# A change to a kernel

A Trainium2 kernel in raw Bass. Each change is traced through the code before it is run; then its result is given, and at the end why.

## The inputs

From the reference program:

~~~python
D_MODEL = 1024
BATCH = 1
SEQ = 1024
DEPTH = 1
HEAD_DIM = 64
Q_BLOCK = 128
EPS = 1e-6
A_HEADS = 8
A_W = A_HEADS * HEAD_DIM
B_HEADS = 8
B_W = B_HEADS * HEAD_DIM
B_Q_RANK = 256
B_KV_RANK = 128
IDX_HEADS = 8
IDX_DIM = 32
IDX_TOPK_MAX = 256
C_GROUPS = ((128, 1), (512, 4), (2048, 16))
C_HEADS_PER_GROUP = 4
C_HEADS = C_HEADS_PER_GROUP * len(C_GROUPS)
C_W = C_HEADS * HEAD_DIM
IN_WIDTHS = (A_W, A_W, A_W, A_HEADS, A_W,
             B_Q_RANK, B_KV_RANK, IDX_DIM, IDX_HEADS, B_W,
             C_W, C_W, C_W, C_W,
             D_MODEL, D_MODEL, D_MODEL)
D_IN = sum(IN_WIDTHS)
kernel_name = "hybrid_fox_dsa_dilated_gated"
F32 = jnp.float32
_drawn_inputs = setup_inputs
def setup_inputs(seed: int = 0) -> dict:
    key = jax.random.key(seed)
    ks = jax.random.split(key, 16)
    nrm = lambda k, shape, fan_in: jax.random.normal(k, shape, F32) * (fan_in ** -0.5)
    return {
        "x": jax.random.normal(ks[0], (BATCH, SEQ, D_MODEL), F32),
        "norm_g": 1.0 + 0.05 * jax.random.normal(ks[1], (DEPTH, D_MODEL), F32),
        "w_in": nrm(ks[2], (DEPTH, D_MODEL, D_IN), D_MODEL),
        "b_forget": 1.0 + 0.5 * jax.random.normal(ks[3], (DEPTH, A_HEADS), F32),
        "g_cq": 1.0 + 0.05 * jax.random.normal(ks[4], (DEPTH, B_Q_RANK), F32),
        "w_uq": nrm(ks[5], (DEPTH, B_Q_RANK, B_W), B_Q_RANK),
        "w_uq_idx": nrm(ks[6], (DEPTH, B_Q_RANK, IDX_HEADS * IDX_DIM), B_Q_RANK),
        "g_ckv": 1.0 + 0.05 * jax.random.normal(ks[7], (DEPTH, B_KV_RANK), F32),
        "w_ukv": nrm(ks[8], (DEPTH, B_KV_RANK, 2 * HEAD_DIM), B_KV_RANK),
        "w_a": nrm(ks[9], (DEPTH, A_W, D_MODEL), A_W),
        "w_b": nrm(ks[10], (DEPTH, B_W, D_MODEL), B_W),
        "w_c": nrm(ks[11], (DEPTH, C_W, D_MODEL), C_W),
        "w_o": nrm(ks[12], (DEPTH, D_MODEL, D_MODEL), D_MODEL),
        "final_g": 1.0 + 0.05 * jax.random.normal(ks[13], (D_MODEL,), F32),
    }
def setup_inputs(seed=0):
    import zlib
    import numpy as np
    out = dict(_drawn_inputs(seed))
    spreads = {}
    factors = {'g_ckv': 6.884}
    for name, (base, spread) in spreads.items():
        noise = np.random.default_rng([zlib.crc32(name.encode()), seed]).standard_normal(out[name].shape)
        drawn = base * np.exp(spread * noise) if base else spread * noise
        out[name] = __import__('jax').numpy.asarray(drawn.astype(out[name].dtype))
    for name, factor in factors.items():
        out[name] = (out[name] * factor).astype(out[name].dtype)
    return out
~~~

## The kernel

This version passes the check below. Parts that the changes do not touch are left out, as marked.

~~~python
from contextlib import ExitStack
import numpy as np
import concourse.bass as bass
from concourse import mybir
P = 128
D = 1024
T = 1024
KC = D // P
TB = T // P
HALF = 512
HD = 64
A_HEADS, B_HEADS, C_HEADS, IDX_HEADS = 8, 8, 12, 8
IDX_DIM = 32
TOPK = 256
ROUNDS = TOPK // 8
EPS = 1e-6
SCALE = HD ** -0.5
C_GROUPS = ((128, 1), (512, 4), (2048, 16))
NEG = -1e30
CAUSAL = -1e38
TAKEN = -3e38
SELECT_US = {"c": (0.8, 0.8), "c_merge": (0.6, 0.0), "a": (0.0, 2.5)}
WIDTHS = (("qa", 512), ("ka", 512), ("va", 512), ("fa", 8), ("za", 512), ("cq", 256), ("ckv", 128), ("kidx", 32),
          ("widx", 8), ("zb", 512), ("qc", 768), ("kc", 768), ("vc", 768), ("zc", 768), ("ga", D), ("gb", D), ("gc", D))
COL, at = {}, 0
for _n, _w in WIDTHS:
    COL[_n] = at
    at += _w
D_IN = at
F32, F32R, BF16 = mybir.dt.float32, mybir.dt.float32r, mybir.dt.bfloat16
ALU = mybir.AluOpType
ACTF = mybir.ActivationFunctionType
# ... lines 33 to 39 stand in the diff
def c_slope(h):
# ... lines 41 to 47 stand in the diff
        return b, uses[b] - 1
    def ring():
        count["ring"] += 1
        return use(2 + count["ring"] % 2)
    def nxt(name, n=1):
        count[name] += n
        return count[name] - n
# ... lines 55 to 61 left out
    def tile_pieces(kind, c, src, chunks=KC, **kw):
        u = [use(0), use(1)]
        tiles[kind, c] = u
        def read(th):
            name = kind[0] if kind[0] in "zgw" and len(kind) == 2 else kind
            if name == "z":
                share = ring()
                step("share", br=kw["br"], c=c, th=th, u=share)
                step("z", c=c, u=u, th=th, zn=nxt("z"), share=share, **kw)
                if th:
# ... lines 72 to 77 stand in the diff
            last = base + nk == chunks
            blocks.append(dict(kind=kind, nk=nk, c=c, base=base, last=last, done=u[1]))
            n = len(blocks) - 1
            for th in range(2):
# ... lines 82 to 107 left out
    def softmax_run(units, before, rate):
        n = len(units)
        defer[0] = True
        for s in range(n + 3):
            for f in before.get(s, []):
                f()
            if s < n:
                units[s].update(S=nxt("S"), unit=nxt("unit"))
                units_seen.append(units[s])
                plan.append(("logits", units[s]))
# ... lines 118 to 134 stand in the diff
        units, before = [], {}
        for ch in range(NCH[br]):
            def v_turns(ch=ch):
                flush()
                for half in range(2):
                    tiles["V" + br, ch, half] = ring()
                    step("v_turn", br=br, ch=ch, half=half, use=tiles["V" + br, ch, half])
                fill.extend(qkv(br, ch + 1) if ch + 1 < NCH[br] else after())
            at = len(units)
            before.setdefault(at, []).append(v_turns)
            for hh in range(2):
# ... lines 146 to 150 left out
                for b in range(TB):
                    W = {0: P * min(b + 1, 2), 1: P * (b % 2 + 1), 2: P}[ch // 2] if br == "c" else P * (b + 1)
# ... lines 153 to 174 left out
    for th in range(2):
        for kc in range(KC):
# ... lines 177 to 181 left out
    for name, first, n in (("cq", 0, 2), ("ckv", 2, 1)):
# ... lines 183 to 217 left out
    step("phase", name="a")
    attend("a", lambda: [])
    step("phase", name="b")
    share_turns("a")
# ... lines 222 to 228 stand in the diff
    pump(2)
    share_turns("b")
    flush()
    step("phase", name="o")
# ... lines 233 to 237 left out
    return plan, blocks, dict(unit_of_tp=unit_of_tp, units=units_seen, tiles=tiles, first_wo=first_wo)
def hybrid_layer_kernel(nc, x, norm_g, w_in, b_forget, g_cq, w_uq, w_uq_idx, g_ckv, w_ukv, w_a, w_b, w_c, w_o, final_g,
                        out):
    plan, blocks, info = build_plan()
    tiles, units = info["tiles"], info["units"]
    with ExitStack() as ctx:
        def sb(name, shape, dt=F32, es=ctx):
            return es.enter_context(nc.sbuf_tensor(name, shape, dt))
        def psum(name, cols):
            return ctx.enter_context(nc.psum_tensor(name, [P, cols], F32))
        def sem(name):
            return ctx.enter_context(nc.semaphore(name))
        hs = sb("hs", [P, 2, KC, T], F32R)
        w_raw = sb("w_raw", [P, RAW, 4, P])
        w_hl = sb("w_hl", [P, SPL, 2, 4, P], F32R)
        score = sb("score", [P, P * TB * (TB + 1) // 2])
        rowsT = sb("rowsT", [ROWS, T], F32R)
        sel = sb("sel", [ROWS, A_HEADS, HD], F32R)
# ... lines 256 to 270 stand in the diff
        def at(kib, name, shape, dt=F32):
            with ExitStack() as es:
                if kib:
                    sb(name + "_below", [P, int(kib * 256)], F32, es)
                return sb(name, shape, dt, es)
        xn, junk = at(0, "xn", [P, TB, D]), at(36, "junk", [P, D])
        cq_hl, ckv_hl = at(0, "cq_hl", [P, 2, 2, T], F32R), at(16, "ckv_hl", [P, 2, T], F32R)
        ix_hl = at(52, "ix_hl", [P, 2, 2, IDX_HEADS, 4, IDX_DIM], F32R)
        uq_hl = at(68, "uq_hl", [P, 2, 2, B_HEADS, 2, HD], F32R)
        ukv_hl, kidx_hl = at(84, "ukv_hl", [P, 2, 3, HD], F32R), at(36, "kidx_hl", [P, T], F32R)
        c_raw = [at(k, f"c_raw{n}", [P, T]) for n, k in enumerate((28, 32, 48))]
        c_tmp, small = at(40, "c_tmp", [P, 2, T]), at(86, "small", [P, T])
# ... lines 283 to 297 stand in the diff
        statT, natS = at(24, "statT", [8, 3, T]), at(36, "natS", [P, TB, 3, 2, 4])
        eS, wS, shareN = at(37, "eS", [P, 3, TB, 4]), at(38, "wS", [P, 3, TB, 4]), at(39, "shareN", [P, TB, 3, 4])
        mxS = at(40, "mxS", [P, TB, 4])
        shareC, selC = at(64, "shareC", [ROWS, T], F32R), at(68, "selC", [ROWS, C_HEADS, HD], F32R)
# ... lines 302 to 309 left out
        fg, junk_o = score[:, 0:D], score[:, D:2 * D]
        bank = [psum(f"bank{i}", HALF) for i in range(4)]
        slot = [psum(f"slot{i}", T) for i in range(2)]
        banks8 = [bank[0][:], bank[1][:], bank[2][:], bank[3][:], slot[0][:, 0:HALF], slot[0][:, HALF:T],
# ... lines 314 to 323 stand in the diff
        w_high, w_low, w_used = sem("w_high"), sem("w_low"), sem("w_used")
        bank_full = [sem(f"bank_full{i}") for i in range(4)]
        bank_free = [sem(f"bank_free{i}") for i in range(4)]
        s_full, s_free, logit_ready = sem("s_full"), sem("s_free"), sem("logit_ready")
        high_ready, low_ready = sem("high_ready"), sem("low_ready")
        pool_consts, pool_causal, pool_srow = sem("pool_consts"), sem("pool_causal"), sem("pool_srow")
        ones_ready, ssq_ready, var_ready, sd_ready, xs_ready = (sem(n) for n in
            ("ones_ready", "ssq_ready", "var_ready", "sd_ready", "xs_ready"))
        pw_high, pw_low = sem("pw_high"), sem("pw_low")
# ... lines 333 to 338 stand in the diff
        st_d, st_e, share_ready = sem("st_d"), sem("st_e"), sem("share_ready")
        z_tanh, z_mul, mixed = sem("z_tanh"), sem("z_mul"), sem("mixed")
        kv_in, qb_in = sem("kv_in"), [sem(f"qb_in{i}") for i in range(2)]
        bias_b = sem("bias_b")
        m_high, m_low, o_full, o_free, res_ready = (sem(n) for n in ("m_high", "m_low", "o_full", "o_free", "res_ready"))
        o_ssq, o_var, o_sd, out_ready, stored = (sem(n) for n in ("o_ssq", "o_var", "o_sd", "out_ready", "stored"))
        act_chain, dve_chain = sem("act_chain"), sem("dve_chain")
        ended = {e: sem(f"ended_{e}") for e in ("pe", "act", "dve", "pool")}
        def full(eng, u):
            eng.wait_ge(bank_full[u[0]], u[1] + 1)
        def freed(eng, u):
            eng.wait_ge(bank_free[u[0]], u[1] + 1)
        def claim(pe, u):
            if u[1]:
                pe.wait_ge(bank_free[u[0]], u[1])
# ... lines 354 to 368 left out
        for n, b in enumerate(blocks):
            rows = slice(b.get("base", 0) * P, (b.get("base", 0) + b["nk"]) * P)
# ... lines 371 to 384 left out
        def v_tokens(br, ch, t, b):
            g = ch // 2 if br == "c" else 0
            if g == 1:
                return t.rearrange("q (x r) -> q r x", r=4)[:, b // 2, (b % 2) * P:(b % 2 + 1) * P]
            return t[:, b * P:(b + 1) * P]
# ... lines 390 to 404 left out
        steps = {}
        for kind, a in plan:
# ... lines 407 to 412 left out
        for u in units:
            last_S[u["br"], u["ch"]] = u["S"]
            last_pv[u["br"], u["ch"]] = u["pv"]
            last_unit[u["br"], 2 * u["ch"] + u["hh"]] = u["unit"]
        units_c = [u for u in units if u["br"] == "c"]
        stat_uses = [a["use"] for a in steps["stat_turn"]]
# ... lines 419 to 426 stand in the diff
            with nc.allow_non_contiguous_dma(reason="parameters, one value per partition"):
                sp.dma_start(gn[:], norm_g[0].rearrange("(k p) -> p k", p=P)).then_inc(consts_in, 16)
                sp.dma_start(gq[:, 0:2], g_cq[0].rearrange("(k p) -> p k", p=P)).then_inc(consts_in, 16)
# ... lines 430 to 436 stand in the diff
                         w_uq_idx[0].rearrange("(k p) n -> p k n", p=P)).then_inc(pw_in, 16)
            sp.dma_start(ukv_raw[:].rearrange("p a d -> p (a d)"), w_ukv[0]).then_inc(pw_in, 16)
            for n, (src, _) in enumerate(loads):
                if n >= RAW:
                    sp.wait_ge(w_low, n - RAW + 1)
                for col, ap in src:
                    if col is None:
                        dst = w_raw[:, n % RAW].rearrange("p k c -> p (k c)")
                    else:
                        dst = w_raw[:, n % RAW, 0:blocks[n]["nk"], col:col + ap.shape[2]]
                    sp.dma_start(dst, ap).then_inc(raw_in[n % RAW], 16)
            for b in range(TB):
                sp.wait_ge(out_ready, b + 1)
                sp.dma_start(out[0, b * P:(b + 1) * P, :], xo[b]).then_inc(stored, 16)
            sp.wait_ge(stored, 16 * TB)
        @block.gpsimd
        def _(pool):
            g = nc.gpsimd
            chain = [0]
            def then(ins):
                chain[0] += 1
                ins.then_inc(pool_consts, 1)
                pool.wait_ge(pool_consts, chain[0])
            then(g.memset(ident[:], 0.0))
            then(g.affine_select(ident[:], ident[:], [[-1, P]], ALU.not_equal, 1.0, base=0, channel_multiplier=1))
            then(g.memset(ident_b[:], 0.0))
# ... lines 463 to 472 stand in the diff
                then(g.affine_select(sub, sub, [[-1, HD]], ALU.is_ge, NEG, base=0, channel_multiplier=1))
            for i in range(2):
                m = score_of(i)
                then(g.iota(m, [[1, P * (i + 1)]], base=-P * i, channel_multiplier=-1,
                            allow_small_or_imprecise_dtypes=True))
                then(g.affine_select(m, m, [[-1, P * (i + 1)]], ALU.is_ge, NEG, base=P * i, channel_multiplier=1))
            def load_first_sums(branches):
                for c in range(2):
                    pool.wait_ge(m_stored[c], 16 * (KC // 2) * branches)
                    pool.dma_start(ms[:, c, :], m_dram[c]).then_inc(m_loaded[c], 16)
            k = 0
            for kind, a in plan:
                if kind == "phase":
                    k += 1
                    if a["name"] == "c":
                        pool.wait_ge(kv_spilled, 32)
                        pool.wait_ge(spilled, 16 * B_HEADS)
                        for i in range(2, TB):
                            pool.wait_ge(score_done, i - 1)
                            m = score_of(i)[:, P * i:P * (i + 1)]
                            g.affine_select(m, m, [[-1, P]], ALU.is_ge, CAUSAL, base=0,
                                            channel_multiplier=1).then_inc(pool_causal, 1)
                    if k > 1:
                        phase_end(pool, "pool", k - 1)
                    if a["name"] == "c":
                        g.iota(srow[:], [[1, T]], base=0, channel_multiplier=-1,
# ... lines 499 to 505 stand in the diff
                        pool.dma_start(fg, final_g.rearrange("(o d) -> o d", o=1).to_broadcast([P, D])).then_inc(fg_in, 16)
                        for b in range(TB):
                            pool.dma_start(xo[b], x[0, b * P:(b + 1) * P, :]).then_inc(xo_in, 16)
                            pool.wait_ge(xo_in, 16 * (b + 1))
                elif kind == "rms_sum" and a["name"] == "cq":
                    pool.wait_ge(pw_high, 1)
                    for r in range(2):
                        ins = g.tensor_tensor(uq_hl[:, 1, :, :, r, :], uq_raw[:], uq_hl[:, 0, :, :, r, :].bitcast(F32),
                                          ALU.subtract)
                    ins.then_inc(pw_low, 1)
                    for r in range(4):
                        ins = g.tensor_tensor(ix_hl[:, 1, :, :, r, :], ix_raw[:], ix_hl[:, 0, :, :, r, :].bitcast(F32),
                                          ALU.subtract)
                    ins.then_inc(pw_low, 1)
                    for r, s in ((0, 0), (1, 0), (2, 1)):
                        ins = g.tensor_tensor(ukv_hl[:, 1, r, :], ukv_raw[:, s, :], ukv_hl[:, 0, r, :].bitcast(F32),
# ... lines 522 to 553 left out
        def _(pe):
            def split_product(out_, wh, wl, mh, ml, start, stop):
                pe.matmul(out_, wh, mh, start=start, stop=False)
                pe.matmul(out_, wh, ml, start=False, stop=False)
                return pe.matmul(out_, wl, mh, start=False, stop=stop)
            k = 0
            for kind, a in plan:
# ... lines 561 to 628 left out
                elif kind in ("b_q", "i_q"):
                    w, u, th = (uq_hl if kind == "b_q" else ix_hl), a["u"], a["th"]
                    claim(pe, u)
                    ts = slice(th * HALF, (th + 1) * HALF)
# ... lines 633 to 636 left out
                elif kind == "i_dots":
# ... lines 638 to 642 left out
                    W = (a["i"] + 1) * P
                    for c0 in range(0, W, HALF):
                        c1 = min(W, c0 + HALF)
# ... lines 646 to 664 left out
                elif kind == "logits":
                    br, W = a["br"], a["W"]
                    if br != "b" and a["b"] == 0 and a["hh"] == 0:
                        for w in "qk":
# ... lines 669 to 675 stand in the diff
                    o = slot[a["S"] % 2]
                    if br == "b":
                        q = qb[:, a["h"] % 2, a["b"] * P:(a["b"] + 1) * P]
                        for c0 in range(0, W, HALF):
                            c1 = min(W, c0 + HALF)
                            pe.matmul(o[:, c0:c1], q, khb[:, 0, c0:c1], start=True, stop=False)
                            ins = pe.matmul(o[:, c0:c1], q, khb[:, 1, c0:c1], start=False, stop=True)
# ... lines 683 to 689 stand in the diff
                        elif g == 1:
                            keys = kt[rows, :].rearrange("q (x r) -> q r x", r=4)[:, a["b"] // 2, 0:W]
                        elif g == 2:
                            keys = v_tokens(br, a["ch"], kt[rows, :], a["b"])
                        if br == "c":
                            ins = pe.matmul(o[:, 0:W], q, keys, start=True, stop=True)
# ... lines 696 to 702 stand in the diff
                    pe.wait_ge(s_free, a["S"] + 1)
                    pr = PR[a["br"]][:, a["unit"] % 2]
                    for grp in a["groups"]:
                        claim(pe, grp["use"])
# ... lines 707 to 709 left out
                        ins.then_inc(bank_full[grp["use"][0]], 1)
                elif kind == "pv":
# ... lines 712 to 714 left out
                        freed(pe, tiles["V" + a["br"], a["ch"], 1])
                    claim(pe, a["pv"])
                    n = a["W"] // P
                    first = a["b"] + 1 - n
                    if a["br"] == "c" and a["ch"] // 2 == 1:
                        first = a["b"] // 2 * 2
# ... lines 721 to 730 stand in the diff
                    if a["g"] == 0 and a["half"] == 0:
                        pe.wait_ge(s_free, units_c[-1]["S"] + 1)
                    for j in range(4):
                        b = 4 * a["half"] + j
# ... lines 735 to 789 left out
        def _(act):
# ... lines 791 to 793 left out
            def then(ins):
                chain[0] += 1
                ins.then_inc(act_chain, 1)
                act.wait_ge(act_chain, chain[0])
            def split_high(upto):
                while done[0] < min(upto, len(blocks)):
# ... lines 800 to 803 left out
                    if b["kind"] == "wo":
                        dst = wo_hl[b["half"]][:, 0, b["c"], :]
                        src = w_raw[:, n % RAW].rearrange("p k c -> p (k c)")
                    else:
                        if n >= SPL:
                            block_done(act, n - SPL)
                        dst, src = w_hl[:, n % SPL, 0, 0:b["nk"], :], w_raw[:, n % RAW, 0:b["nk"], :]
                    A(dst, src, ACTF.Copy).then_inc(w_high, 1)
            k = 0
            for kind, a in plan:
                if kind == "phase":
                    k += 1
                    if k > 1:
# ... lines 817 to 824 stand in the diff
                            hb = slice(4 * th, 4 * th + 4)
                            A(rstd[:, 1, hb], rstd[:, 0, hb], ACTF.Sqrt).then_inc(sd_ready, 1)
                        split_high(SPL)
                elif kind == "x_turn":
                    full(act, a["use"])
                    A(hs[:, 0, a["kc"], a["th"] * HALF:(a["th"] + 1) * HALF], bank[a["use"][0]][:], ACTF.Copy,
                      scale=gn[:, a["kc"]:a["kc"] + 1]).then_inc(high_ready, 1)
# ... lines 832 to 834 left out
                elif kind in ("cq", "ckv", "small"):
                    th = a["th"]
                    full(act, a["u"][th])
                    dst = small[:] if kind == "small" else c_raw[a["c"]][:]
                    A(dst[:, th * HALF:(th + 1) * HALF], bank[th][:], ACTF.Copy).then_inc(bank_free[th], 1)
# ... lines 840 to 862 left out
                elif kind == "rms_norm":
                    for c in range(a["n"]):
                        ch = a["first_chunk"] + c
                        act.wait_ge(rms_y, ch + 1)
                        dst = ckv_hl[:, 0, :] if ch == 2 else cq_hl[:, 0, ch, :]
                        for th in range(2):
                            ts = slice(th * HALF, (th + 1) * HALF)
                            A(dst[:, ts], c_raw[ch][:, ts], ACTF.Copy).then_inc(high_ready, 1)
                elif kind == "forget":
# ... lines 872 to 881 left out
                    A(rowsT[0:A_HEADS, :], c_raw[0][0:A_HEADS, :], ACTF.Copy).then_inc(cum_high, 1)
                    A(kidx_hl[0:32, :], small[64:96, :], ACTF.Copy)
                    A(kidx_hl[32:64, :], small[64:96, :], ACTF.Copy)
                    A(kidx_hl[64:128, :], small[64:128, :], ACTF.Copy).then_inc(kidx_high, 1)
                elif kind == "b_k":
                    for th, u in enumerate(a["u"]):
                        full(act, u)
                        A(iq_st[:, 0, th * HALF:(th + 1) * HALF], bank[u[0]][:], ACTF.Copy).then_inc(high_ready, 1)
# ... lines 890 to 896 stand in the diff
                    if kind == "b_q":
                        if h and th == 0:
                            act.wait_ge(spilled, 16 * h)
                        dst, scale = bq_st[:], SCALE * 2.0 ** (h + 1)
                    else:
# ... lines 902 to 905 left out
                        dst, scale = iq_st[:, h % 2, :], 1.0
                    full(act, u)
                    A(dst[:, th * HALF:(th + 1) * HALF], bank[u[0]][:], ACTF.Copy, scale=scale).then_inc(high_ready, 1)
                elif kind == "i_dots":
                    act.wait_ge(s_full, a["S"] + 1)
                    if a["n"] >= 2:
                        act.wait_ge(relu_used, a["n"] - 1)
                    W = (a["i"] + 1) * P
                    A(relu_t[:, a["n"] % 2, 0:W], slot[a["S"] % 2][:, 0:W], ACTF.Relu).then_inc(s_free, 1)
                elif kind in ("qc", "qa", "kc", "ka", "vc", "va"):
                    br, what, th = kind[1], kind[0], a["th"]
                    dst = {"q": Q, "k": K}[what][br][a["c"] % 2] if what != "v" else VT[br]
                    if what == "v" and a["c"] and th == 0:
                        full(act, tiles["V" + br, a["c"] - 1, 1])
# ... lines 920 to 925 stand in the diff
                        src = src.rearrange("p (u c) -> p u c", c=16)
                    A(d, src, ACTF.Copy, scale=SCALE if what == "q" else 1.0).then_inc(bank_free[th], 1)
                elif kind == "v_turn":
                    br = a["br"]
# ... lines 930 to 932 left out
                    A(V[br][a["ch"] % 2][:, 4 * a["half"]:4 * a["half"] + 4, :].rearrange("p b c -> p (b c)"), bank[a["use"][0]][:],
                      ACTF.Copy).then_inc(bank_free[a["use"][0]], 1)
                elif kind == "c_bcast":
                    if a["h"] >= 2:
                        act.wait_ge(logit_ready, last_unit["a", a["h"] - 2] + 1)
                    for th, u in enumerate(a["u"]):
                        full(act, u)
                        A(negc[:, a["h"] % 2, th * HALF:(th + 1) * HALF], bank[u[0]][:], ACTF.Copy,
                          scale=-1.0).then_inc(bank_free[u[0]], 1)
                elif kind == "logits":
                    if a["br"] == "c" and a["b"] == 0:
# ... lines 944 to 950 stand in the diff
                          scale=float(np.float32(c_slope(h)) * np.float32(C_GROUPS[g][1]))).then_inc(bm_ready, 1)
                elif kind == "exp":
                    act.wait_ge(logit_ready, a["unit"] + 1)
                    if a["unit"] >= 2:
                        full(act, units[a["unit"] - 2]["groups"][-1]["use"])
                    mx, dn = stats_of(a)
                    A(PR[a["br"]][:, a["unit"] % 2, 0:a["W"]], slot[a["S"] % 2][:, 0:a["W"]], ACTF.Exp, bias=mx,
# ... lines 958 to 969 stand in the diff
                    y = Y[br][HD * a["hh"]:HD * a["hh"] + HD, ch, :]
                    src = bank[a["pv"][0]][0:HD, 0:P]
                    if br == "c" and ch // 2 == 2:
                        y = y.rearrange("q (u c) -> q c u", c=16)[:, 2 * b:2 * b + 2, :]
# ... lines 974 to 976 left out
                    A(y, src, ACTF.Copy).then_inc(bank_free[a["pv"][0]], 1)
# ... lines 978 to 1041 left out
        def _(dve):
# ... lines 1043 to 1045 left out
            def then(ins):
                chain[0] += 1
                ins.then_inc(dve_chain, 1)
                dve.wait_ge(dve_chain, chain[0])
# ... lines 1050 to 1098 left out
            for kind, a in plan:
                if kind == "phase":
# ... lines 1101 to 1105 left out
                    if a["name"] == "x":
# ... lines 1107 to 1110 left out
                        for th in range(2):
# ... lines 1112 to 1116 left out
                            for i in range(4 * th, 4 * th + 4):
                                v.tensor_scalar(xn[:, i, :], xn[:, i, :], rstd[:, 2, i:i + 1], None,
                                                ALU.mult).then_inc(xs_ready, 1)
# ... lines 1120 to 1127 left out
                        dve.wait_ge(pool_consts, 18)
                elif kind == "x_turn":
                    dve.wait_ge(high_ready, a["hs"] + 1)
                    ts = slice(a["th"] * HALF, (a["th"] + 1) * HALF)
# ... lines 1132 to 1140 stand in the diff
                    select(rate[0])
                elif kind == "rms_sum":
                    width = P * a["n"]
                    for th, u in enumerate(a["u"]):
# ... lines 1145 to 1150 left out
                    for th, u in enumerate(a["u"]):
                        dve.wait_ge(rms_var, n0 + th + 1)
                        dve.sem_inc(bank_free[u[0]], 1)
                elif kind == "rms_norm":
# ... lines 1155 to 1159 left out
                    for c in range(a["n"]):
                        ch = a["first_chunk"] + c
                        hl = ckv_hl if ch == 2 else cq_hl[:, :, ch, :]
                        for th in range(2):
                            ts = slice(th * HALF, (th + 1) * HALF)
                            dve.wait_ge(high_ready, a["hs"] + 2 * c + th + 1)
                            low_of(hl[:, 1, ts], c_raw[ch][:, ts], hl[:, 0, ts])
                elif kind == "forget":
# ... lines 1168 to 1170 left out
                    v.tensor_tensor_scan(c_raw[0][0:A_HEADS, :], mn, c_tmp[0:A_HEADS, 0, :], 0.0, ALU.add,
                                         ALU.subtract).then_inc(cum_ready, 1)
                    dve.wait_ge(cum_high, 1)
                    v.tensor_tensor(rowsT[LOW:LOW + A_HEADS, :], c_raw[0][0:A_HEADS, :], rowsT[0:A_HEADS, :].bitcast(F32),
                                    ALU.subtract).then_inc(cum_low, 1)
                    dve.wait_ge(kidx_high, 1)
                    v.tensor_tensor(kidx_hl[64:128, :], small[64:128, :], kidx_hl[64:128, :].bitcast(F32),
                                    ALU.subtract).then_inc(kidx_low, 1)
                elif kind == "natural":
                    for half, u in enumerate(a["u"]):
                        full(dve, u)
# ... lines 1182 to 1187 stand in the diff
                        dve.wait_ge(high_ready, a["hs"] + th + 1)
                        low_of(iq_st[:, 1, ts], bank[u[0]][:], iq_st[:, 0, ts])
                    for th, u in enumerate(a["u"]):
                        dve.wait_ge(low_ready, a["hs"] + th + 1)
                        dve.sem_inc(bank_free[u[0]], 1)
                elif kind in ("b_q", "i_q"):
                    q_t = bq_st[:] if kind == "b_q" else iq_st[:, a["h"] % 2, :]
                    spans = ((64, 128),) if kind == "b_q" else ((32, 64), (96, 128))
                    scale = SCALE * 2.0 ** (a["h"] + 1) if kind == "b_q" else 1.0
                    th, u = a["th"], a["u"]
                    ts = slice(th * HALF, (th + 1) * HALF)
                    dve.wait_ge(high_ready, a["hs"] + 1)
                    for p0, p1 in spans:
                        ins = v.scalar_tensor_tensor(q_t[p0:p1, ts], bank[u[0]][p0:p1, :], scale,
                                                     q_t[p0:p1, ts].bitcast(F32), ALU.mult, ALU.subtract)
                    ins.then_inc(low_ready, 1)
                    dve.wait_ge(low_ready, a["hs"] + 1)
                    dve.sem_inc(bank_free[u[0]], 1)
                elif kind == "i_dots":
                    W, i = (a["i"] + 1) * P, a["i"]
# ... lines 1208 to 1215 left out
                    if a["h"] == IDX_HEADS - 1:
                        dve.wait_ge(relu_used, a["n"] + 1)
                        dve.sem_inc(score_done, 1)
                elif kind == "logits":
                    dve.wait_ge(s_full, a["S"] + 1)
# ... lines 1221 to 1223 left out
                    if a["br"] == "c":
                        dve.wait_ge(bm_ready, 2 * a["ch"] + a["hh"] + 1)
                    o = slot[a["S"] % 2][:, 0:a["W"]]
                    slope = 2.0 ** (-(a["h"] + 1)) if a["br"] == "b" else 1.0
                    v.tensor_tensor_reduce(o, o, logit_bias(a), -slope, 0.0, ALU.add, ALU.min,
# ... lines 1229 to 1240 stand in the diff
                    nm = [natS[:, :, g, 0, :] for g in range(3)]
                    dn = [natS[:, :, g, 1, :] for g in range(3)]
                    then(v.tensor_tensor(mxS[:], nm[0], nm[1], ALU.min))
                    then(v.tensor_tensor(mxS[:], mxS[:], nm[2], ALU.min))
                    for g in range(3):
                        ins = v.tensor_tensor(eS[:, g], mxS[:], nm[g], ALU.subtract)
# ... lines 1247 to 1256 left out
                elif kind == "share_turn":
                    br, u = a["br"], a["use"]
                    n, rows, ts = C_HEADS if br == "c" else A_HEADS, shares[br], slice(a["half"] * HALF, (a["half"] + 1) * HALF)
# ... lines 1260 to 1266 left out
                elif kind == "z":
                    br, c, th = a["br"], a["c"], a["th"]
                    ts = slice(th * HALF, (th + 1) * HALF)
# ... lines 1270 to 1325 left out
def kernel(**inputs):
# ... lines 1327 to 1332 left out
    for name in _INS:
        a = _np.ascontiguousarray(inputs[name])
        arrays[f"in_{name}_dram"] = a
        args.append(nc.dram_tensor(f"in_{name}_dram", a.shape, _mybir.dt.from_np(a.dtype), kind="ExternalInput").ap())
    for i, (shape, dtype) in enumerate(_OUTS):
        dt = _mybir.dt.from_np(_np.dtype(dtype))
        args.append(nc.dram_tensor(f"out_{i}_dram", shape, dt, kind="ExternalOutput").ap())
# ... lines 1340 to 1342 left out
~~~

## The check

Each version is built for the chip and then run in the instruction-level simulator with its race detector on. The run must end, and the outputs must be finite and agree with the reference within bounds. A version can fail by a data race, a semaphore race, a deadlock, NaN or inf, wrong values, a read of memory that it has not written, or a refusal by the build. The simulator fills memory that was never written with NaN and refuses most reads of bytes that still belong to an earlier tile. The race detector takes semaphore waits and drains, with what follows from them, as order. Queue order serves between TensorE's matmuls and transposes, except in the row-tile case below; on another engine it does not order a compute instruction's write after an earlier compute instruction's read, whatever the distance. It also counts as data races, when nothing orders them, two engines on one PSUM bank and 32-partition quadrant, reads included; two matmuls from different row tiles of one tiling mode into one bank and quadrant; and two Pool instructions in which different Q7 cores both read or both write the same 16 partitions, the cores being counted from each operand's start partition. A wait on an engine's compute instruction covers its earlier compute instructions. Most reads of SBUF or PSUM bytes last written under another tensor's name are refused, padding included.

## Change 1, to the kernel above

~~~diff
--- before.py
+++ after.py
@@ -33,7 +33,7 @@
 AX = mybir.AxisListType
 RAW = 3
 SPL = 3
-PTS = 4
+PTS = {"a": 4, "b": 2, "c": 4}
 LOW = 32
 ROWS = LOW + C_HEADS
 NCH = {"a": 4, "b": 4, "c": 6}
@@ -41,7 +41,7 @@
     return float(np.float32(2.0 ** (-8.0 * (h + 1) / C_HEADS)))
 def build_plan():
     plan, uses, blocks = [], [0] * 4, []
-    count = {"ring": 0, "tp": 0, "hs": 0, "S": 0, "unit": 0, "z": 0}
+    count = {"ring": 0, "tp": 0, "hs": 0, "S": 0, "unit": 0, "z": 0, "bp": 0, "qk": 0}
     tiles, unit_of_tp, units_seen = {}, [], []
     def use(b):
         uses[b] += 1
@@ -72,6 +72,8 @@
                     for t in range(2):
                         step("z_split", c=c, th=t, zn=count["z"] - 2 + t, hs=nxt("hs"), br=kw["br"])
             else:
+                if name in ("qa", "ka"):
+                    kw["n"] = nxt("qk")
                 step(name, c=c, u=u, th=th, **kw)
         for base in range(0, chunks, 4):
             nk = min(4, chunks - base)
@@ -118,17 +120,19 @@
             if 1 <= s <= n:
                 plan.append(("exp", units[s - 1]))
             pump(rate)
-            if s >= 3:
-                units[s - 3]["pv"] = ring()
-                plan.append(("pv", units[s - 3]))
             if 2 <= s <= n + 1:
                 x = units[s - 2]
                 chunks = x["W"] // P
                 x["groups"] = []
                 for c0 in range(0, chunks, 4):
                     x["groups"].append(dict(use=ring(), tp=nxt("tp"), c0=c0, nc=min(4, chunks - c0)))
+                    if x["br"] == "b":
+                        x["groups"][-1]["bp"] = nxt("bp")
                     unit_of_tp.append(x)
                 plan.append(("turn", x))
+            if s >= 3:
+                units[s - 3]["pv"] = ring()
+                plan.append(("pv", units[s - 3]))
             flush_later()
         defer[0] = False
     def attend(br, after):
@@ -222,7 +226,7 @@
     fill.append(merge("a"))
     pump(3)
     softmax_run([dict(br="b", ch=h // 2, hh=h % 2, b=b, W=(b + 1) * P, h=h)
-                 for h in range(B_HEADS) for b in range(TB)], {}, 1.0)
+                 for h in range(B_HEADS) for b in range(TB)], {}, 0.95)
     flush()
     step("phase", name="b_merge")
     fill.append(merge("b"))
@@ -256,15 +260,17 @@
         ident = sb("ident", [P, P])
         ident_b = sb("ident_b", [P, P], BF16)
         tri_b = sb("tri_b", [P, P], BF16)
-        band = sb("band", [P, 2 * P])
-        pairs = sb("pairs", [P, P])
+        with ExitStack() as es:
+            vb_low = sb("vb_low", [P, TB, HD], F32R, es)
+        c_tables = sb("c_tables", [P, 9 * HD])
+        band, pairs = c_tables[:, 0:2 * P], c_tables[:, 2 * P:3 * P]
+        stat = c_tables[:, 3 * P:9 * HD].rearrange("p (g b a h) -> p g b a h", g=3, b=TB, a=2)
         gn = sb("gn", [P, KC])
         gq = sb("gq", [P, 3])
         bf = sb("bf", [A_HEADS, 1])
         wnat = sb("wnat", [P, TB, IDX_HEADS])
         den = wnat
         top8 = sb("top8", [P, 8])
-        stat = sb("stat", [P, 3, TB, 2, 4])
         nmax = sb("nmax", [P, 8])
         ssq = sb("ssq", [P, TB])
         rstd = sb("rstd", [P, 3, TB])
@@ -283,15 +289,17 @@
         uq_raw, ix_raw = at(90, "uq_raw", [P, 2, B_HEADS, HD]), at(94, "ix_raw", [P, 2, IDX_HEADS, IDX_DIM])
         ukv_raw, ones = at(96, "ukv_raw", [P, 2, HD]), at(96.5, "ones", [P, P])
         iq_st, bq_st, relu_t = at(40, "iq_st", [P, 2, T], F32R), at(32, "bq_st", [P, T], F32R), at(86, "relu_t", [P, 2, T])
-        v_st = at(94, "v_st", [P, TB, HD])
+        v_st = at(48, "v_st", [P, 2, TB, HD], F32R)
         Y = {"c": at(0, "yc", [P, 6, T]), "a": at(0, "ya", [P, 4, T]), "b": at(64, "yb", [P, 4, T])}
-        Q = {"c": [at(k, f"qc{k}", [P, T]) for k in (24, 36)], "a": [at(k, f"qa{k}", [P, T]) for k in (80, 16)]}
-        K = {"c": [at(k, f"kc{k}", [P, T]) for k in (28, 40)], "a": [at(k, f"ka{k}", [P, T]) for k in (84, 20)]}
-        V = {"c": [at(k, f"vc{k}", [P, TB, P]) for k in (32, 44)], "a": [at(k, f"va{k}", [P, TB, P]) for k in (88, 24)],
-             "b": at(96, "vb", [P, TB, HD])}
-        VT = {"c": at(48, "vtc", [P, T]), "a": at(92, "vta", [P, T])}
+        Q = {"c": [at(k, f"qc{k}", [P, T]) for k in (24, 36)],
+             "a": [at(k, f"qa{k}", [P, 2, T], F32R) for k in (80, 16)]}
+        K = {"c": [at(k, f"kc{k}", [P, T]) for k in (28, 40)],
+             "a": [at(k, f"ka{k}", [P, 2, T], F32R) for k in (88, 56)]}
+        V = {"c": [at(k, f"vc{k}", [P, TB, P]) for k in (32, 44)], "a": [at(k, f"va{k}", [P, TB, P]) for k in (68, 24)],
+             "b": at(96, "vb", [P, TB, HD], F32R)}
+        VT = {"c": at(48, "vtc", [P, T]), "a": at(72, "vta", [P, T])}
         PR = {"c": at(52, "pc", [P, 2, 2 * P]), "a": at(28, "pa", [P, 2, T]), "b": at(32, "pb", [P, 2, T])}
-        PT = {"c": at(54, "ptc", [P, PTS, 4, P]), "a": at(36, "pta", [P, PTS, 4, P]), "b": at(40, "ptb", [P, PTS, 4, P])}
+        PT = {"c": at(54, "ptc", [P, 4, 4, P]), "a": at(36, "pta", [P, 4, 4, P]), "b": at(40, "ptb", [P, 2, 2, 4, P], F32R)}
         bmc = at(62, "bmc", [P, 2, 2 * P])
         negc, selA = at(44, "negc", [P, 2, T]), at(52, "selA", [ROWS, A_HEADS, P], F32R)
         khb, qb, srow = at(80, "khb", [P, 2, T], F32R), at(88, "qb", [P, 2, T], F32R), at(76, "srow", [P, T])
@@ -314,10 +322,10 @@
                   slot[1][:, 0:HALF], slot[1][:, HALF:T]]
         qb_dram = nc.dram_tensor("qb_scratch", [B_HEADS, P, T], F32R, kind="Internal").ap()
         kb_dram = nc.dram_tensor("kb_scratch", [P, 2, T], F32R, kind="Internal").ap()
-        vb_dram = nc.dram_tensor("vb_scratch", [P, TB, HD], F32, kind="Internal").ap()
+        vb_dram = nc.dram_tensor("vb_scratch", [P, 2, TB, HD], F32R, kind="Internal").ap()
         m_dram = nc.dram_tensor("merged_scratch", [KC, P, T], F32, kind="Internal").ap()
         consts_in, fg_in, xo_in = sem("consts_in"), sem("fg_in"), sem("xo_in")
-        x_in = [sem(f"x_in{i}") for i in range(2)]
+        x_in = [sem(f"x_in{i}") for i in range(TB)]
         m_stored, m_loaded = [sem(f"m_stored{i}") for i in range(2)], [sem(f"m_loaded{i}") for i in range(2)]
         pw_in = sem("pw_in")
         raw_in = [sem(f"raw_in{i}") for i in range(RAW)]
@@ -333,6 +341,8 @@
         rms_sq, rms_var, rms_sd, rms_y = sem("rms_sq"), sem("rms_var"), sem("rms_sd"), sem("rms_y")
         fg_l, cum_ready, kidx_high, kidx_low = sem("fg_l"), sem("cum_ready"), sem("kidx_high"), sem("kidx_low")
         rows_zero, cum_high, cum_low = sem("rows_zero"), sem("cum_high"), sem("cum_low")
+        qk_high = sem("qk_high")
+        vh_ready, ph_ready = sem("vh_ready"), sem("ph_ready")
         kv_spilled, spilled = sem("kv_spilled"), sem("spilled")
         relu_used, score_done = sem("relu_used"), sem("score_done")
         bm_ready, sel_ready = sem("bm_ready"), sem("sel_ready")
@@ -419,8 +429,9 @@
         share_uses = {br: [a["use"] for a in steps["share_turn"] if a["br"] == br] for br in "cab"}
         shares = {"c": shareC, "a": rowsT, "b": rowsT}
         def turned_room(eng, grp):
-            if grp["tp"] >= PTS:
-                full(eng, info["unit_of_tp"][grp["tp"] - PTS]["pv"])
+            pts = PTS[info["unit_of_tp"][grp["tp"]]["br"]]
+            if grp["tp"] >= pts:
+                full(eng, info["unit_of_tp"][grp["tp"] - pts]["pv"])
         block = ctx.enter_context(nc.Block())
         @block.sync
         def _(sp):
@@ -430,7 +441,7 @@
                 sp.dma_start(gq[:, 2:3], g_ckv[0].rearrange("(k p) -> p k", p=P)).then_inc(consts_in, 16)
                 sp.dma_start(bf[:], b_forget[0].rearrange("(h o) -> h o", o=1)).then_inc(consts_in, 16)
             for i in range(TB):
-                sp.dma_start(xn[:, i, :], x[0, i * P:(i + 1) * P, :]).then_inc(x_in[i // 4], 16)
+                sp.dma_start(xn[:, i, :], x[0, i * P:(i + 1) * P, :]).then_inc(x_in[i], 16)
             sp.dma_start(uq_raw[:].rearrange("p k h d -> p k (h d)"),
                          w_uq[0].rearrange("(k p) n -> p k n", p=P)).then_inc(pw_in, 16)
             sp.dma_start(ix_raw[:].rearrange("p k h d -> p k (h d)"),
@@ -463,10 +474,10 @@
             then(g.affine_select(ident_b[:], ident_b[:], [[-1, P]], ALU.not_equal, 1.0, base=0, channel_multiplier=1))
             then(g.memset(tri_b[:], 0.0))
             then(g.affine_select(tri_b[:], tri_b[:], [[-1, P]], ALU.is_ge, NEG, base=0, channel_multiplier=1))
-            then(g.iota(band[:], [[1, 2 * P]], base=-P, channel_multiplier=-1, allow_small_or_imprecise_dtypes=True))
-            then(g.affine_select(band[:], band[:], [[-1, 2 * P]], ALU.is_ge, NEG, base=P, channel_multiplier=1))
-            then(g.affine_select(band[:], band[:], [[1, 2 * P]], ALU.is_ge, NEG, base=0, channel_multiplier=-1))
-            then(g.memset(pairs[:], NEG))
+            then(g.iota(band, [[1, 2 * P]], base=-P, channel_multiplier=-1, allow_small_or_imprecise_dtypes=True))
+            then(g.affine_select(band, band, [[-1, 2 * P]], ALU.is_ge, NEG, base=P, channel_multiplier=1))
+            then(g.affine_select(band, band, [[1, 2 * P]], ALU.is_ge, NEG, base=0, channel_multiplier=-1))
+            then(g.memset(pairs, NEG))
             for a in range(2):
                 sub = pairs[HD * a:HD * a + HD, HD * a:HD * a + HD]
                 then(g.iota(sub, [[1, HD]], base=0, channel_multiplier=-1, allow_small_or_imprecise_dtypes=True))
@@ -499,7 +510,8 @@
                                allow_small_or_imprecise_dtypes=True).then_inc(pool_srow, 1)
                     if a["name"] == "b":
                         pool.dma_start(khb[:], kb_dram).then_inc(kv_in, 16)
-                        pool.dma_start(V["b"][:], vb_dram).then_inc(kv_in, 16)
+                        pool.dma_start(V["b"][:], vb_dram[:, 0]).then_inc(kv_in, 16)
+                        pool.dma_start(vb_low[:], vb_dram[:, 1]).then_inc(kv_in, 16)
                     if a["name"] == "b_merge":
                         load_first_sums(2)
                     if a["name"] == "o":
@@ -669,7 +681,7 @@
                             for u in tiles[w + br, a["ch"]]:
                                 freed(pe, u)
                     if br == "b" and a["b"] == 0:
-                        pe.wait_ge(kv_in, 32)
+                        pe.wait_ge(kv_in, 48)
                         pe.wait_ge(qb_in[a["h"] % 2], 16 * (a["h"] // 2 + 1))
                     if a["S"] >= 2:
                         pe.wait_ge(s_free, a["S"] - 1)
@@ -683,7 +695,8 @@
                     else:
                         rows = slice(HD * a["hh"], HD * a["hh"] + HD)
                         qt, kt = Q[br][a["ch"] % 2], K[br][a["ch"] % 2]
-                        q = v_tokens(br, a["ch"], qt[rows, :], a["b"])
+                        if br == "c":
+                            q = v_tokens(br, a["ch"], qt[rows, :], a["b"])
                         g = a["ch"] // 2 if br == "c" else 0
                         if br == "c" and g == 0:
                             keys = kt[rows, (a["b"] + 1) * P - W:(a["b"] + 1) * P]
@@ -696,7 +709,9 @@
                         else:
                             for c0 in range(0, W, HALF):
                                 c1 = min(W, c0 + HALF)
-                                pe.matmul(o[:, c0:c1], q, kt[rows, c0:c1], start=True, stop=c1 < W)
+                                tq = slice(a["b"] * P, (a["b"] + 1) * P)
+                                split_product(o[:, c0:c1], qt[rows, 0, tq], qt[rows, 1, tq], kt[rows, 0, c0:c1],
+                                              kt[rows, 1, c0:c1], True, c1 < W)
                             ins = pe.matmul(o[:, W - P:W], ident_b[:], tri_b[:], start=False, stop=True)
                     ins.then_inc(s_full, 1)
                 elif kind == "turn":
@@ -721,10 +736,13 @@
                     for grp in a["groups"]:
                         for j in range(grp["nc"]):
                             c = grp["c0"] + j
-                            v = (V["b"][:, c, :] if a["br"] == "b" else
-                                 V[a["br"]][a["ch"] % 2][:, first + c, HD * a["hh"]:HD * a["hh"] + HD])
-                            ins = pe.matmul(bank[a["pv"][0]][0:HD, 0:P], v, PT[a["br"]][:, grp["tp"] % PTS, j, :],
-                                            start=c == 0, stop=c == n - 1)
+                            o, pt = bank[a["pv"][0]][0:HD, 0:P], PT[a["br"]][:, grp["tp"] % PTS[a["br"]]]
+                            if a["br"] == "b":
+                                ins = split_product(o, V["b"][:, c, :], vb_low[:, c, :], pt[:, 0, j, :], pt[:, 1, j, :],
+                                                    c == 0, c == n - 1)
+                            else:
+                                v = V[a["br"]][a["ch"] % 2][:, first + c, HD * a["hh"]:HD * a["hh"] + HD]
+                                ins = pe.matmul(o, v, pt[:, j, :], start=c == 0, stop=c == n - 1)
                     ins.then_inc(bank_full[a["pv"][0]], 1)
                 elif kind == "stat_turn":
                     claim(pe, a["use"])
@@ -817,8 +835,8 @@
                         phase_end(act, "act", k - 1)
                     if a["name"] == "x":
                         for th in range(2):
-                            act.wait_ge(x_in[th], 16 * 4)
                             for i in range(4 * th, 4 * th + 4):
+                                act.wait_ge(x_in[i], 16)
                                 then(A(junk[:], xn[:, i, :], ACTF.Square, accum_out=ssq[:, i:i + 1]))
                             act.sem_inc(ssq_ready, 1)
                             act.wait_ge(var_ready, th + 1)
@@ -890,7 +908,7 @@
                 elif kind == "b_v":
                     u = a["u"][0]
                     full(act, u)
-                    A(v_st[:].rearrange("p b d -> p (b d)"), bank[u[0]][:], ACTF.Copy).then_inc(bank_free[u[0]], 1)
+                    A(v_st[:, 0].rearrange("p b d -> p (b d)"), bank[u[0]][:], ACTF.Copy).then_inc(vh_ready, 1)
                 elif kind in ("b_q", "i_q"):
                     h = a["h"]
                     th, u = a["th"], a["u"]
@@ -920,6 +938,13 @@
                     elif what != "v" and a["c"] >= 2 and th == 0:
                         act.wait_ge(s_full, last_S[br, a["c"] - 2] + 1)
                     full(act, a["u"][th])
+                    if kind in ("qa", "ka"):
+                        if kind == "ka" and a["c"] == 1 and th == 0:
+                            for s in range(2):
+                                act.wait_ge(m_stored[s], 16 * (KC // 2))
+                        A(dst[:, 0, th * HALF:(th + 1) * HALF], bank[th][:], ACTF.Copy,
+                          scale=SCALE if what == "q" else 1.0).then_inc(qk_high, 1)
+                        continue
                     d, src = dst[:, th * HALF:(th + 1) * HALF], bank[th][:]
                     if br == "c" and a["c"] // 2 == 2:
                         d = dst[:].rearrange("p (c u) -> p u c", c=16)[:, 32 * th:32 * th + 32, :]
@@ -944,7 +969,7 @@
                         h, g = 2 * a["ch"] + a["hh"], a["ch"] // 2
                         if h >= 2:
                             act.wait_ge(logit_ready, last_unit["c", h - 2] + 1)
-                        m = band[:] if g < 2 else pairs[:]
+                        m = band if g < 2 else pairs
                         if h == 0:
                             act.wait_ge(pool_consts, 14)
                         A(bmc[:, a["hh"], 0:m.shape[1]], m, ACTF.Copy,
@@ -958,12 +983,16 @@
                       scale=-1.0, accum_out=dn).then_inc(s_free, 1)
                 elif kind == "turn":
                     for grp in a["groups"]:
-                        if grp["tp"] % 2 or a["br"] == "a":
+                        b, n = grp["use"][0], grp["nc"]
+                        if a["br"] != "c" or grp["tp"] % 2:
                             full(act, grp["use"])
                             turned_room(act, grp)
-                            b = grp["use"][0]
-                            A(PT[a["br"]][:, grp["tp"] % PTS, 0:grp["nc"], :].rearrange("p c q -> p (c q)"),
-                              bank[b][:, 0:grp["nc"] * P], ACTF.Copy).then_inc(bank_free[b], 1)
+                        if a["br"] == "b":
+                            A(PT["b"][:, grp["tp"] % 2, 0, 0:n, :].rearrange("p c q -> p (c q)"), bank[b][:, 0:n * P],
+                              ACTF.Copy).then_inc(ph_ready, 1)
+                        elif a["br"] == "a" or grp["tp"] % 2:
+                            A(PT[a["br"]][:, grp["tp"] % 4, 0:n, :].rearrange("p c q -> p (c q)"), bank[b][:, 0:n * P],
+                              ACTF.Copy).then_inc(bank_free[b], 1)
                 elif kind == "pv":
                     br, ch, b = a["br"], a["ch"], a["b"]
                     full(act, a["pv"])
@@ -1132,9 +1161,11 @@
                     b = a["use"][0]
                     v.scalar_tensor_tensor(hs[:, 1, a["kc"], ts], bank[b][:], gn[:, a["kc"]:a["kc"] + 1],
                                            hs[:, 0, a["kc"], ts].bitcast(F32), ALU.mult,
-                                           ALU.subtract).then_inc(low_ready, 1)
-                    dve.wait_ge(low_ready, a["hs"] + 1)
-                    dve.sem_inc(bank_free[b], 1)
+                                           ALU.subtract).then_inc(bank_free[b], 1)
+                    if a["hs"] == 2 * KC - 1:
+                        for x_turn in steps["x_turn"]:
+                            freed(dve, x_turn["use"])
+                        dve.sem_inc(low_ready, 2 * KC)
                 elif kind == "block":
                     if a["th"] == 0:
                         split_low(min(a["n"] + SPL, info["first_wo"]))
@@ -1182,6 +1213,17 @@
                         v.tensor_copy(wnat[:, 4 * half:4 * half + 4, :],
                                       bank[u[0]][:].rearrange("p (j c) -> p j c", j=4)[:, :, 32:32 + IDX_HEADS]
                                       ).then_inc(bank_free[u[0]], 1)
+                elif kind in ("qa", "ka"):
+                    th, ts = a["th"], slice(a["th"] * HALF, (a["th"] + 1) * HALF)
+                    t = (Q if kind == "qa" else K)["a"][a["c"] % 2]
+                    dve.wait_ge(qk_high, a["n"] + 1)
+                    v.scalar_tensor_tensor(t[:, 1, ts], bank[th][:], SCALE if kind == "qa" else 1.0, t[:, 0, ts].bitcast(F32),
+                                           ALU.mult, ALU.subtract).then_inc(bank_free[th], 1)
+                elif kind == "b_v":
+                    dve.wait_ge(vh_ready, 1)
+                    b = a["u"][0][0]
+                    v.tensor_tensor(v_st[:, 1].rearrange("p b d -> p (b d)"), bank[b][:],
+                                    v_st[:, 0].bitcast(F32).rearrange("p b d -> p (b d)"), ALU.subtract).then_inc(bank_free[b], 1)
                 elif kind == "b_k":
                     for th, u in enumerate(a["u"]):
                         ts = slice(th * HALF, (th + 1) * HALF)
@@ -1229,12 +1271,16 @@
                                            stats_of(a)[0]).then_inc(logit_ready, 1)
                 elif kind == "turn":
                     for grp in a["groups"]:
-                        if grp["tp"] % 2 == 0 and a["br"] != "a":
+                        b, n = grp["use"][0], grp["nc"]
+                        if a["br"] == "b":
+                            dve.wait_ge(ph_ready, grp["bp"] + 1)
+                            hi, lo = (PT["b"][:, grp["tp"] % 2, part, 0:n, :].rearrange("p c q -> p (c q)") for part in range(2))
+                            v.tensor_tensor(lo, bank[b][:, 0:n * P], hi.bitcast(F32), ALU.subtract).then_inc(bank_free[b], 1)
+                        elif a["br"] == "c" and grp["tp"] % 2 == 0:
                             full(dve, grp["use"])
                             turned_room(dve, grp)
-                            b = grp["use"][0]
-                            v.tensor_copy(PT[a["br"]][:, grp["tp"] % PTS, 0:grp["nc"], :].rearrange("p c q -> p (c q)"),
-                                          bank[b][:, 0:grp["nc"] * P]).then_inc(bank_free[b], 1)
+                            v.tensor_copy(PT["c"][:, grp["tp"] % 4, 0:n, :].rearrange("p c q -> p (c q)"),
+                                          bank[b][:, 0:n * P]).then_inc(bank_free[b], 1)
                     select(rate[1])
                 elif kind == "stat_back":
                     freed(dve, a["use"])
~~~

### Trace

1. Hunks in diff order.
   - `PTS` becomes a dict: a 4, b 2, c 4. Counters `bp` and `qk` are added, and `qa`/`ka` steps carry `n`.
   - `softmax_run`: the turn of unit s-2 now precedes the pv of unit s-3 in the plan, and `bp` is numbered. The b pump rate becomes 0.95.
   - SBUF: `vb_low` overlays a new `c_tables` (band, pairs, stat). `v_st`, Q/K/V/VT of a, `vb` and PT move, grow or change dtype.
   - `vb_dram` doubles. `x_in` gets 8 semaphores. `qk_high`, `vh_ready` and `ph_ready` are new.
   - `turned_room` uses the per-branch depth. The x loads and ACT squares use one semaphore per tile.
   - Pool issues a third `kv_in` DMA, and PE waits 48. The a logits and the b pv become split products.
   - ACT writes high parts for b_v, qa/ka and the b turns; DVE writes the low parts and frees the banks.
   - x_turn: the DVE op frees the bank, and `low_ready` rises by 16 once at the end.

2. Overlay. `vb_low` is 8*64*4 = 2048 bytes. `c_tables` is 576*4 = 2304 bytes, equal to the old 1024+512+768. `stat` takes 192 elements = 3*8*2*4, so its rearrange fits. Could `vb_low` overwrite live tables? Its load sits in phase "b", after `phase_end(pool, ...)`; band and pairs are read by `m = band if g < 2 else pairs` for c. `stat` is turned for c by `stat_turn`. The body of `stats_of` for a and b is left out. No printed line reads the overwritten bytes in b.

3. kv_in. The three DMAs are `khb`, `V["b"]` and `vb_low`, 3*16 = 48, matched by `pe.wait_ge(kv_in, 48)`. Only the full total means all have landed, which is what is waited on. The source `vb_dram[:, 0]` is [P, TB, HD] F32R, the same dtype as the destination.

4. v_st at 48 KiB, 4 KiB long, ends at 52 where `ix_hl` starts. It shares bytes with `c_raw[2]`. Is ckv still being read when ACT writes `v_st[:, 0]`? ACT does `full(act, u)` on the b_v product, which consumes `ckv_hl`, whose low part is made from `c_raw[2]`. The PE wait is in left-out lines; the data dependence needs it. On the other side, `VT["c"]` is at 48 too, and ACT waits `kv_spilled, 32` in left-out lines of `i_q` before it writes there. DVE waits `vh_ready` 1, with one b_v step of 512 columns, then frees the bank, so a spill that waits on that bank sees both halves.

5. Branch a layout: Q 80-88 and 16-24, K 88-96 and 56-64, V 68-72 and 24-28, VT 72-76, PR 28-36, PT 36-44, negc 44-52, selA 52-56. These are disjoint among themselves. K[1] has an explicit wait for `m_stored` 64 on both slots before its first write. The buffers of lines 302 to 309 are not printed, so VT at 72 stays a small open point.

6. qa/ka counts. `n` runs 0, 1, 2, ... in read order, ACT increments `qk_high` once per step, and DVE waits `n + 1`. DVE then increments `bank_free[th]` once, replacing ACT's increment. PE's `freed` on those tiles therefore covers high and low. Scale is 64**-0.5 = 0.125, exact for both. The DVE op has one PSUM tensor and one SBUF tensor, legal by the Trainium skill's PSUM page.

7. x_turn. `bank_free` rises on completion of the DVE op, which waited for `high_ready`, so ACT's read is finished. At hs 15, DVE waits for all 16 frees and adds 16 to `low_ready`, the total that 16 single increments gave. `x_in[i]` receives 16 once and is waited at 16. Both close.

8. Transposed buffers in b. PT b holds 2*2*4*128*4 = 8192 bytes, 40-48 KiB, two slots by `tp % 2`. High goes by ACT after `full` and `turned_room`; low goes by DVE after `ph_ready >= bp + 1`, and DVE alone frees the bank. Reuse of a slot needs the pv of the unit that owned `tp - 2`. Where does that pv stand in the plan now?

9. Short rows first. Let unit u of head 0 have b = u. For b = 0..3 each unit has one group. At s = u + 2 the plan holds turn(u), then pv(u-1). The slot for tp t was last owned by unit u-2, whose pv came one s earlier, so PE can already have done it.

10. Middle trip, b = 4: W = 640, 5 chunks, groups g0 and g1. With base tp t (ignoring the constant carried in), unit 3 has t-1 and unit 2 has t-2. g0 needs pv(2), which is done. g1 needs pv(3), which follows turn(4) on PE. Ring banks are handed out by `use(2 + count["ring"] % 2)`: g0 takes X, g1 takes Y, pv(3) takes X. pv(3) claims X after g0 is copied, and g0 waits only for pv(2). This trip goes through.

11. Next trip, b = 5, W = 768, groups t+2 and t+3. `unit_of_tp[t]` and `unit_of_tp[t+1]` are both unit 4. The plan at this s is logits, exp, pump, turn(5), pv(4). The groups and the pv draw rings consecutively, with no pump between: g0 on X', g1 on Y', pv(4) on X' again.

12. Following the engines: PE transposes g0 into X' and g1 into Y', then reaches pv(4) and `claim(pe, a["pv"])`, which waits `bank_free[X'] >= u[1]`, a count that includes g0's release. That release comes from DVE's low subtraction, which waits `ph_ready` for g0. ACT's copy of g0 stands behind `turned_room(act, grp)`, that is `full` on pv(4)'s bank use. Only the last matmul of pv(4) increments that.

13. Could something break the ring? A third ring bank does not exist: `2 + ... % 2` gives only 2 and 3. `claim` skips its wait only when `u[1]` is 0, and these banks have been used many times. PE runs its stream in plan order, so pv(4) cannot pass its own wait. The pv before it, pv(3), lies in an earlier s and cannot satisfy `u[1] + 1` for pv(4)'s later use. The rate 0.95 only moves fill steps and never lands between turn and pv. The cycle PE → DVE → ACT → PE is closed.

14. Branches a and c under the new order: depth 4 with at most two groups per unit, so turn(u) needs at the newest pv(u-2), which precedes it. They run, and the fault waits for phase b.

15. Weighing. The overlay, counts and spill sizes close on printed lines; VT's neighbours are partly hidden and only a possible fault. The cycle at b = 5 of the first b head does not depend on timing, since two slots are both held by unit 4 while its pv is queued behind a bank that unit 5's copy must release. The forecast is that the run stops in phase b with PE, ACT and DVE waiting on one another.

Verdict before the run: it deadlocks (chance of passing: 3 in 100).

### Result

The version deadlocked.

~~~text
DeadlockException: Deadlock detected!
simulate(): machine quiescent with 44 timeline(s) still parked — deadlock:
  core 0 I-13447: parked on SemWait { wait: SyncWait { sync_type: semaphore, id: 125, ant_name: Some("bank_full3"), wait_mode: sem_ge_imm, wait_value: Some(239), wait_reg: None }, receive_overhead_ns: 8 }
  core 0 I-16838: parked on SemWait { wait: SyncWait { sync_type: semaphore, id: 158, ant_name: Some("ph_ready"), wait_mode: sem_ge_imm, wait_value: Some(7), wait_reg: None }, receive_overhead_ns: 7 }
  core 0 I-315: parked on SemWait { wait: SyncWait { sync_type: semaphore, id: 120, ant_name: Some("w_low"), wait_mode: sem_ge_imm, wait_value: Some(120), wait_reg: None }, receive_overhead_ns: 0 }
[cut]
~~~

## Trying a fix

Steps 10 to 12 found it. `ph_ready` at 7 is DVE waiting for `bp` 6, g0 of unit 5. `bank_full3` at 239 is likely ACT's `turned_room` on pv(4). The `w_low` line is the sync queue's. PE's line is cut. The pv must precede that turn.

~~~diff
--- before.py
+++ after.py
@@ -121,4 +121,7 @@
                 plan.append(("exp", units[s - 1]))
             pump(rate)
+            if s >= 3:
+                units[s - 3]["pv"] = ring()
+                plan.append(("pv", units[s - 3]))
             if 2 <= s <= n + 1:
                 x = units[s - 2]
@@ -131,7 +134,4 @@
                     unit_of_tp.append(x)
                 plan.append(("turn", x))
-            if s >= 3:
-                units[s - 3]["pv"] = ring()
-                plan.append(("pv", units[s - 3]))
             flush_later()
         defer[0] = False
~~~

With pv(u-1) ahead of turn(u), a unit of two groups finds both slots' owner already issued, and the ring banks it claims are released by earlier steps. Every wait on a printed softmax line points backwards in the plan. The order is the one that passed before the change. What remains is a second fault in the rest of phase b, in the spill of `v_st` or in the overlays with hidden buffers, which the deadlock could have concealed. Chance of passing: 87 in 100.

The patched version passed the check.

The run confirms that putting the pv back in front of the turn cures the deadlock; the patched version was not run on a chip. It gives up the turn-first order in a and c too, where step 14 finds depth 4 enough, so a branch-b condition would have kept more of the change. That narrower form is untested. Assigning the `w_low` wait to the sync queue, like the "likely" for `bank_full3`, rests partly on left-out lines.

## Why change 1 failed

The rule is the code's own waits: a step that fills a slot must not stand in front of the step that empties it when the filler also holds the bank which the emptier claims and can release that bank only after the slot is emptied. Before the change, the pv came first and the buffer was four deep; either alone breaks this ring. A chip would hang too: the waits are unsatisfiable on any timing, which the Trainium skill's page on debugging hangs lists as a cause.

The trace in hindsight. The forecast was right. Steps 9 to 12 decided it and hold, above all step 12, which closes the ring. Step 10 correctly clears b = 4: its second group waits for pv(3), whose bank is released by its first group, which needs only pv(2). Step 4 rested on left-out lines for the PE wait and the spill, step 2 on the unprinted `stats_of`, and step 5 left `VT` at 72 open. The deadlock settles none of these; the patched version keeps that layout and spill and passed, which closes them for the checker only.

To carry over. When a change reduces a buffer's depth or reorders producer and consumer in a shared plan, find the first trip where one unit fills every slot. Check there that its consumer is issued before the next producer or, if it comes after, that nothing on the way to it, the claim of its PSUM bank included, waits for a release which that producer must make.
